# A change to a kernel

A Trainium2 kernel in Tile for eight cores. Each change is traced through the code before it is run; then its result is given, and at the end why.

## The inputs

From the reference program:

~~~python
D_MODEL = 2048
BATCH = 1
SEQ = 512
DEPTH = 1
D_MIX = D_MODEL
D_FOURIER = D_MIX // 2
N_FOURIER_GROUPS = 4
FOURIER_GROUP = D_FOURIER // N_FOURIER_GROUPS
D_MLSTM = D_MIX - D_FOURIER
N_MLSTM_HEADS = 4
HEAD_V = D_MLSTM // N_MLSTM_HEADS
HEAD_QK = HEAD_V // 2
D_QK = N_MLSTM_HEADS * HEAD_QK
N_GATES = 4 * N_MLSTM_HEADS
D_IN = D_FOURIER + 2 * D_QK + 2 * D_MLSTM + N_GATES
CHUNK = 64
D_FF = 5632
CONV_W = 3
N_MOD = 6
EPS = 1e-6
M_INIT = -1e30
kernel_name = "hybrid_fnet_mlstm_convffn_adaln_block"
_drawn_inputs = setup_float32
def setup_float32(seed: int = 0) -> dict:
    key = jax.random.key(0)
    ks = jax.random.split(key, 20)
    f32 = jnp.float32
    H = N_MLSTM_HEADS
    x = jax.random.normal(ks[0], (BATCH, SEQ, D_MODEL), f32)
    c = jax.random.normal(ks[1], (BATCH, D_MODEL), f32)
    w_ada = jax.random.normal(ks[2], (D_MODEL, N_MOD * D_MODEL), f32) * (0.5 * D_MODEL ** -0.5)
    b_ada = 0.02 * jax.random.normal(ks[3], (N_MOD * D_MODEL,), f32)
    norm1_w = 1.0 + 0.02 * jax.random.normal(ks[4], (D_MODEL,), f32)
    w_in = jax.random.normal(ks[5], (D_MODEL, D_IN), f32) * (D_MODEL ** -0.5)
    bi_f = -1.0 + 0.1 * jax.random.normal(ks[6], (H,), f32)
    bf_f = jnp.linspace(3.0, 6.0, H, dtype=f32) + 0.1 * jax.random.normal(ks[7], (H,), f32)
    bi_b = -1.0 + 0.1 * jax.random.normal(ks[8], (H,), f32)
    bf_b = jnp.linspace(3.0, 6.0, H, dtype=f32) + 0.1 * jax.random.normal(ks[9], (H,), f32)
    b_gates = jnp.concatenate([bi_f, bf_f, bi_b, bf_b])
    mlstm_norm_w = 1.0 + 0.02 * jax.random.normal(ks[10], (D_MLSTM,), f32)
    w_out = jax.random.normal(ks[11], (D_MIX, D_MODEL), f32) * (D_MIX ** -0.5)
    norm2_w = 1.0 + 0.02 * jax.random.normal(ks[12], (D_MODEL,), f32)
    w_up = jax.random.normal(ks[13], (D_MODEL, 2 * D_FF), f32) * (D_MODEL ** -0.5)
    w_conv = jax.random.normal(ks[14], (CONV_W, 2 * D_FF), f32) * (CONV_W ** -0.5)
    b_conv = 0.02 * jax.random.normal(ks[15], (2 * D_FF,), f32)
    w_down = jax.random.normal(ks[16], (D_FF, D_MODEL), f32) * (D_FF ** -0.5)
    norm_f_w = 1.0 + 0.02 * jax.random.normal(ks[17], (D_MODEL,), f32)
    return {"x": x, "c": c, "w_ada": w_ada, "b_ada": b_ada, "norm1_w": norm1_w,
            "w_in": w_in, "b_gates": b_gates, "mlstm_norm_w": mlstm_norm_w, "w_out": w_out,
            "norm2_w": norm2_w, "w_up": w_up, "w_conv": w_conv, "b_conv": b_conv,
            "w_down": w_down, "norm_f_w": norm_f_w}
def setup_float32(seed=0):
    import zlib
    import numpy as np
    out = dict(_drawn_inputs(seed))
    spreads = {}
    factors = {'norm1_w': 8.0, 'mlstm_norm_w': 27.951, 'norm2_w': 8.0, 'b_conv': 8.0, 'norm_f_w': 8.182}
    for name, (base, spread) in spreads.items():
        noise = np.random.default_rng([zlib.crc32(name.encode()), seed]).standard_normal(out[name].shape)
        drawn = base * np.exp(spread * noise) if base else spread * noise
        out[name] = __import__('jax').numpy.asarray(drawn.astype(out[name].dtype))
    for name, factor in factors.items():
        out[name] = (out[name] * factor).astype(out[name].dtype)
    return out
def setup_inputs():
    return {k: jnp.asarray(v).astype(jnp.bfloat16) for k, v in setup_float32(0).items()}
~~~

## The kernel

This version passes the check below. Parts that the changes do not touch are left out, as marked.

~~~python
import ml_dtypes
import numpy as np
import concourse.bass as bass
from concourse import mybir
BF = mybir.dt.bfloat16
F32 = mybir.dt.float32
ALU = mybir.AluOpType
ACT = mybir.ActivationFunctionType
GROUPS = [list(range(8))]
AXES = ("core_a", "core_b", "hbm")
EPS = 1e-6
P = 128
SEQ = 512
FF = 704
NCH = 11
def input_shard_spec():
    return {"w_out": (None, AXES), "w_down": (AXES, None)}
def _tables():
    t = np.arange(512)[:, None].astype(np.float64)
    s = np.arange(512)[None, :].astype(np.float64)
    ang = 2 * np.pi * ((t * s) % 512) / 512
    cs = np.concatenate([np.cos(ang)[:, 0:257], np.sin(ang)[:, 1:256]], axis=1)
# ... lines 23 to 38 left out
def kernel(tc, ins, outs):
# ... lines 40 to 43 left out
    d_f = nc.inline_tensor(f32t, "ktab_f")
    def allgather(dst, src, pat):
        with tc.collective(replica_groups=GROUPS, shared_outs=[dst], sems=1) as cc:
            (recv,) = cc.sems
            inc = cc.remote_dma_broadcast_einops(dst, src, remote_sem=recv, repeat=pat)
            cc.wait_inc(recv, inc, acquire=[dst])
    history = []
    small = []
    def load(out_, in_, depth=3, after=None):
        i = nc.sync.dma_start(out=out_, in_=in_)
        if after is not None:
            tc.add_manual_dep(
                getattr(i, "ins", i),
                after.name,
                mybir.DependencyInfo(mybir.DependencyClass.Sync, mybir.DependencyReason.DATA),
                reason="keeps the queues free for the exchange",
            )
        if len(history) >= depth:
            tc.add_manual_dep(
                getattr(i, "ins", i),
                history[-depth].name,
                mybir.DependencyInfo(mybir.DependencyClass.Sync, mybir.DependencyReason.DATA),
                reason="bounded load queue",
            )
        history.append(getattr(i, "ins", i))
        if small:
            o, s_ = small.pop(0)
            nc.sync.dma_start(out=o, in_=s_)
    def alltoall(dst, src, pat="R P S F -> S P R F"):
        with tc.collective(replica_groups=GROUPS, shared_outs=[dst], sems=1) as cc:
            (recv,) = cc.sems
            inc = cc.remote_dma_broadcast_einops(dst, src, remote_sem=recv, rearrange=pat)
            cc.wait_inc(recv, inc, acquire=[dst])
    ET = mybir.EngineType
# ... lines 78 to 83 left out
    ):
# ... lines 85 to 88 left out
        identb = kp.tile([P, 128], BF, name="identb")
        cst = kp.tile([P, 4, 512], BF, name="cst")
        cgsg = kp.tile([P, 2, 2, 256], BF, name="cgsg")
        ftab = kp.tile([P, 5, 128], F32, name="ftab")
        identf, tri_le, tri_ge = ftab[:, 0, :], ftab[:, 1, :], ftab[:, 2, :]
        ones_f = kp.tile([P, 128], F32, name="ones_f")
        ones_b = kp.tile([P, 128], BF, name="ones_b")
        eps_t = kp.tile([P, 1], F32, name="eps_t")
# ... lines 97 to 99 left out
        rt1 = kp.tile([46, 128], BF, name="rt1")
        rt2 = kp.tile([64, 128], BF, name="rt2")
        vec1 = kp.tile([P, 46], F32, name="vec1")
        vec2 = kp.tile([P, 4, NCH], F32, name="vec2")
        bg = kp.tile([P, 16], BF, name="bg")
        nfw = kp.tile([P, 256], BF, name="nfw")
        mnw = kp.tile([P, 128], BF, name="mnw")
        modv = kp.tile([P, 12], F32, name="modv")
        sc = kp.tile([P, 16, 2], BF, name="sc")
        scf = kp.tile([P, 16], F32, name="scf")
        wout = kp.tile([P, 16, 256], BF, name="wout")
        wcs = kp.tile([P, 8, 2, 256], BF, name="wcs")
        wup = kp.tile([P, 16, 1472], BF, name="wup")
        xq = kp.tile([P, 2, 8, 260], F32, name="xq")
        xo = kp.tile([P, 4, 256], BF, name="xo")
        xoT = kp.tile([P, 2, 512], BF, name="xoT")
# ... lines 116 to 129 left out
        with (
            tc.sbuf_pool(name="wada", bufs=2) as wap,
            tc.sbuf_pool(name="ph1", bufs=1) as p1,
        ):
            ada_tiles = {}
            ada_src = ins["w_ada"].rearrange("(k p) c -> p k c", p=128)
            def load_ada(i, n=4, pool=None, after=None):
                t = (pool or wap).tile([P, 16, 256], BF, name="wada")
                s = 16 // n
                for q in range(n):
                    load(
                        t[:, s * q : s * q + s, :],
                        ada_src[:, s * q : s * q + s, bass.ds(pid * 256 + i * 2048, 256)],
                        after=after if q == 0 else None,
                    )
                ada_tiles[i] = t
            def calc_ada(i):
                t = ada_tiles[i]
                ps = psm.tile([P, 2, 2], F32, name="sm")
# ... lines 149 to 160 left out
            wg = p1.tile([P, 16, 16], BF, name="wg")
            wqk = p1.tile([P, 16, 128], BF, name="wqk")
            wuvo = p1.tile([P, 16, 384], BF, name="wuvo")
            xT = p1.tile([P, 16, 512], BF, name="xT")
            pb = p1.tile([P, 4, 384], BF, name="pb")
            px_cm = tc.sbuf_pool(name="px", bufs=1)
            px = px_cm.__enter__()
            xts = []
            for i in range(4):
                if i == 2:
                    load_ada(0)
                    load_ada(1)
                xt = px.tile([P, 2048], BF, name=f"xt{i}")
                for q in range(2):
                    load(xt[:, q * 1024 : q * 1024 + 1024], ins["x"][0, i * 128 : i * 128 + 128, q * 1024 : q * 1024 + 1024])
                xts.append(xt)
            qbase = 1024 + (pid % 2) * 512 + (pid // 2) * 128
            for q in range(2):
                load(wqk[:, 8 * q : 8 * q + 8, :], wsrc[:, 8 * q : 8 * q + 8, bass.ds(qbase, 128)])
            load(wg[:], wsrc[:, :, 4096:4112])
            for q in range(2):
# ... lines 182 to 186 left out
                if q == 0:
                    load(ftab[:], d_f[:, :].rearrange("p (a c) -> p a c", a=5))
            load(cst[:], d_bf[:, 128 : 128 + 2048].rearrange("p (a c) -> p a c", a=4))
            small.append((mnw[:], ins["mlstm_norm_w"][bass.ds(pid * 128, 128)].unsqueeze(0).to_broadcast([P, 128])))
            small.append((nfw[:], ins["norm_f_w"][bass.ds(pid * 256, 256)].unsqueeze(0).to_broadcast([P, 256])))
            for q in range(4):
                src = ins["b_conv"] if q == 0 else ins["w_conv"][q - 1]
                r0 = q * NCH
                small.append((rt2[r0 : r0 + 5, :], src[bass.ds(pid * FF, 640)].rearrange("(m p) -> m p", p=128)))
                small.append((rt2[r0 + 5 : r0 + 6, 0:64], src[bass.ds(pid * FF + 640, 64)].unsqueeze(0)))
                small.append((rt2[r0 + 5 : r0 + 6, 64:128], src[bass.ds(pid * FF + 5632 + 640, 64)].unsqueeze(0)))
                small.append(
                    (rt2[r0 + 6 : r0 + 11, :], src[bass.ds(pid * FF + 5632, 640)].rearrange("(m p) -> m p", p=128))
                )
            def load_wout():
                for q in range(4):
                    load(wout[:, 4 * q : 4 * q + 4, :], ins["w_out"].rearrange("(k p) c -> p k c", p=128)[:, 4 * q : 4 * q + 4, :])
                load(cgsg[:], d_bf[:, 2176 : 2176 + 1024].rearrange("p (a t c) -> p a t c", a=2, t=2))
            upsrc = ins["w_up"].rearrange("(k p) c -> p k c", p=128)
            def load_up(c0, c1, after=None):
                for q in range(4):
                    for v in range(2):
                        load(
                            wup[:, 4 * q : 4 * q + 4, 768 * v + c0 : 768 * v + c1],
                            upsrc[:, 4 * q : 4 * q + 4, bass.ds(pid * FF + v * 5632 + c0, c1 - c0)],
                            after=after if q == 0 and v == 0 else None,
                        )
            tps = ptp.tile([P, 64], BF, name="tp")
            nc.tensor.transpose(tps[:, 0:46], rt1[:], identb[0:46, 0:46])
            nc.vector.tensor_copy(vec1[:], tps[:, 0:46])
            nc.scalar.activation(scf[:], vec1[:, 0:16], ACT.Silu)
# ... lines 218 to 220 left out
            rx = p1.tile([P, 4], F32, name="rx")
            g1 = p1.tile([P, 16], F32, name="g1")
            shl = p1.tile([P, 16, 2], BF, name="shl")
            wgf = p1.tile([P, 16, 16], F32, name="wgf")
            wg2 = p1.tile([P, 16, 32], BF, name="wg2")
            def x_tile(i):
                xt = xts[i]
                nc.scalar.activation(junk, xt[:], ACT.Square, accum_out=rx[:, i : i + 1])
                for hf in range(2):
                    tp = ptp.tile([P, 8, 128], BF, name="tp")
                    for k in range(8):
                        kk = hf * 8 + k
                        nc.tensor.transpose(tp[:, k, :], xt[:, kk * 128 : kk * 128 + 128], identb[:])
                    nc.vector.tensor_copy(xT[:, hf * 8 : hf * 8 + 8, i * 128 : i * 128 + 128], tp[:])
            x_tile(0)
            x_tile(1)
            wrm = kp.tile([P, 1], F32, name="wrm")
            nc.scalar.activation(wrm[:], eps_t[:], ACT.Sqrt)
            calc_ada(0)
            calc_ada(1)
# ... lines 241 to 243 left out
            mg = kp.tile([P, 8, 4], F32, name="mg")
            allgather(mg[:], modv[:, 0:4], "R p f -> S p R f")
            for i in range(4):
                nc.gpsimd.tensor_copy(xo[:, i, :], xts[i][:, bass.ds(pidg * 256, 256)])
            x_tile(2)
            nc.vector.scalar_tensor_tensor(
# ... lines 250 to 252 left out
                in1=vec1[:, 28:44].rearrange("p (r h) -> p r h", h=2),
                op0=ALU.add,
                op1=ALU.mult,
            )
# ... lines 257 to 260 left out
            px_cm.__exit__(None, None, None)
            pm_cm = tc.sbuf_pool(name="pm", bufs=1, reuse_waits="tile")
            pm_ = pm_cm.__enter__()
            qkh = p1.tile([P, 16, 128], BF, name="qkh")
            qkl = p1.tile([P, 16, 128], BF, name="qkl")
            def split(k0, k1):
                for k in range(k0, k1):
                    nc.scalar.mul(qkh[:, k, :], wqk[:, k, :], g1[:, k : k + 1])
                    nc.vector.scalar_tensor_tensor(
                        out=qkl[:, k, :], in0=wqk[:, k, :], scalar=g1[:, k : k + 1], in1=qkh[:, k, :], op0=ALU.mult, op1=ALU.subtract
                    )
            nc.vector.tensor_tensor(
# ... lines 273 to 276 left out
            split(0, 4)
            nc.scalar.activation(rx[:], rx[:], ACT.Sqrt, scale=1.0 / 2048, bias=eps_t[:])
            nc.vector.reciprocal(rx[:], rx[:])
            split(4, 8)
            rxd = pm_.tile([P, 4, 128], F32, name="nmd", bufs=2)
            for i in range(4):
                nc.vector.tensor_scalar(out=rxd[:, i, :], in0=identb[:], scalar1=rx[:, i : i + 1], scalar2=None, op0=ALU.mult)
            rxb = pm_.tile([P, 512], F32, name="rxb")
            split(8, 11)
            split(11, 16)
            sw = p1.tile([P, 4], F32, name="sw")
            gsh = p1.tile([P, 16], F32, name="gsh")
            gall = p1.tile([P, 4, 16], F32, name="gall")
            hdv = pidv // 2
            gsel = pm_.tile([P, 4, 4], F32, name="gsel")
            gI = [gsel[:, :, 0], gsel[:, :, 2]]
            fg = pm_.tile([P, 2, 4], F32, name="fg")
            lf = pm_.tile([P, 2, 4], F32, name="lf")
            ea = pm_.tile([P, 2, 4], F32, name="ea")
            def gates():
                pgs = psm.tile([P, 16], F32, name="sm")
                for e in range(2):
                    for k in range(16):
                        nc.tensor.matmul(
                            pgs[:],
                            lhsT=shl[:, k, e : e + 1].to_broadcast([P, 128]),
                            rhs=wg[:, k, :],
                            start=(e == 0 and k == 0),
                            stop=(e == 1 and k == 15),
                        )
                nc.vector.tensor_tensor(out=gsh[:], in0=pgs[:], in1=bg[:], op=ALU.add)
                pg = psm.tile([P, 4, 32], F32, name="sm")
                for i in range(4):
                    for k in range(16):
                        nc.tensor.matmul(
                            pg[:, i, :], lhsT=xT[:, k, i * 128 : i * 128 + 128], rhs=wg2[:, k, :], start=(k == 0), stop=(k == 15)
                        )
                nc.vector.tensor_copy(gall[:], pg[:, :, 0:16])
                nc.vector.tensor_tensor(out=gall[:], in0=gall[:], in1=pg[:, :, 16:32], op=ALU.add)
                nc.vector.tensor_tensor(out=gall[:], in0=gall[:], in1=rx[:].unsqueeze(2).to_broadcast([P, 4, 16]), op=ALU.mult)
                nc.vector.tensor_tensor(out=gall[:], in0=gall[:], in1=gsh[:].unsqueeze(1).to_broadcast([P, 4, 16]), op=ALU.add)
                nc.vector.tensor_copy(
                    gsel[:],
                    gall[:].rearrange("p i (j h) -> p i j h", h=4)[:, :, :, bass.ds(hdv, 1)].rearrange(
                        "p i j h -> p i (j h)"
                    ),
                )
                for d in range(2):
                    nc.vector.tensor_copy(fg[:, d, :], gsel[:, :, 1 + 2 * d])
            psw = None
            def shift_half(q):
                for m in range(3):
                    for k in range(8 * q, 8 * q + 8):
                        nc.tensor.matmul(
                            psw[:, q, m, :],
                            lhsT=wuvo[:, k, m * 128 : m * 128 + 128],
                            rhs=shl[:, k, :],
                            start=(k % 8 == 0),
                            stop=(k % 8 == 7),
                        )
            brow = p1.tile([P, 384], F32, name="brow")
            Fc = pm_.tile([P, 2, 4], F32, name="Fc")
            av = pm_.tile([P, 2, 4], F32, name="av")
            mrow = [pm_.tile([1, 512], F32, name=f"mrow{d}") for d in range(2)]
            emv = pm_.tile([P, 2, 4], F32, name="emv")
            nones = pm_.tile([1, 128], F32, name="nones")
            nc.vector.memset(nones[:], -1.0)
            Dm = [pm_.tile([P, 4, 512], BF, name=f"Dm{d}") for d in range(2)]
            zer = pm_.tile([P, 4], F32, name="zer")
            nc.vector.memset(zer[:], 0.0)
            ex = pm_.tile([P, 2, 4], F32, name="ex")
            vs = pm_.tile([P, 4, 128], BF, name="vs")
            def forget_sums():
                nc.vector.scalar_tensor_tensor(
                    out=lf[:], in0=fg[:], scalar=0.0, in1=ea[:], op0=ALU.min, op1=ALU.subtract
                )
                for d in range(2):
                    rev = slice(None) if d == 0 else slice(None, None, -1)
                    nc.vector.tensor_tensor_scan(
                        out=ex[:, d, rev],
                        data0=lf[:, d, rev],
                        data1=zer[:],
                        initial=0.0,
                        op0=ALU.add,
                        op1=ALU.add,
                    )
                nc.vector.tensor_tensor(out=ex[:], in0=ex[:], in1=lf[:], op=ALU.subtract)
                pf = psm.tile([P, 2, 4], F32, name="sm")
                for d, tri in enumerate((tri_le, tri_ge)):
                    nc.tensor.matmul(pf[:, d, :], lhsT=tri, rhs=lf[:, d, :], start=True, stop=False)
                    nc.tensor.matmul(pf[:, d, :], lhsT=ones_f[:], rhs=ex[:, d, :], start=False, stop=True)
                nc.vector.tensor_copy(Fc[:], pf[:])
                for d in range(2):
                    nc.vector.tensor_tensor(out=av[:, d, :], in0=gI[d], in1=Fc[:, d, :], op=ALU.subtract)
            def scan_rows(d):
                pr = ptp.tile([1, 512], F32, name="tp")
                for i in range(4):
                    nc.tensor.transpose(pr[0:1, i * 128 : i * 128 + 128], av[:, d, i : i + 1], identf)
                arow = pm_.tile([1, 512], F32, name="arow")
                nc.scalar.copy(arow[:], pr[:])
                rev = slice(None) if d == 0 else slice(None, None, -1)
                nc.vector.tensor_tensor_scan(
                    out=mrow[d][:, rev],
                    data0=arow[:, rev],
                    data1=arow[:, rev],
                    initial=-1e30,
                    op0=ALU.max,
                    op1=ALU.max,
                )
            def row_max(d):
                nmb = ptp.tile([P, 512], F32, name="tp")
                nc.tensor.matmul(nmb[:], lhsT=nones[:], rhs=mrow[d][:], start=True, stop=True)
                nmd = pm_.tile([P, 4, 128], F32, name="nmd", bufs=2)
                nmb4 = nmb[:].rearrange("p (i c) -> p i c", i=4)
                nc.vector.tensor_tensor(
                    out=nmd[:], in0=nmb4, in1=ftab[:, 3 + d, :].unsqueeze(1).to_broadcast([P, 4, 128]), op=ALU.add
                )
                for i in range(4):
                    lo, hi = ((i + 1) * 128, 512) if d == 0 else (0, i * 128)
                    if hi > lo:
                        nc.scalar.activation(Dm[d][:, i, lo:hi], nmb[:, lo:hi], ACT.Exp, bias=av[:, d, i : i + 1])
                    nc.scalar.activation(
                        Dm[d][:, i, i * 128 : i * 128 + 128], nmd[:, i, :], ACT.Exp, bias=av[:, d, i : i + 1]
                    )
                return nmb4
            def guard(d, nmb4):
                mdg = pm_.tile([P, 4, 128], F32, name="nmd", bufs=2)
                nc.vector.tensor_tensor(out=mdg[:], in0=nmb4, in1=identf.unsqueeze(1).to_broadcast([P, 4, 128]), op=ALU.mult)
                nc.vector.reduce_sum(emv[:, d, :], mdg[:], axis=mybir.AxisListType.X)
                nc.vector.tensor_tensor(out=emv[:, d, :], in0=emv[:, d, :], in1=Fc[:, d, :], op=ALU.subtract)
                nc.scalar.activation(emv[:, d, :], emv[:, d, :], ACT.Exp)
            def scale_v(k0, k1):
                for k in range(k0, k1):
                    nc.vector.tensor_scalar(
                        out=wuvo[:, k, :], in0=wuvo[:, k, :], scalar1=g1[:, k : k + 1], scalar2=None, op0=ALU.mult
                    )
            def scale_s(k0, k1):
                for k in range(k0, k1):
                    nc.scalar.mul(wuvo[:, k, :], wuvo[:, k, :], g1[:, k : k + 1])
            pq_ = pacc.tile([P, 512], F32, name="acc")
            for k in range(16):
                nc.tensor.matmul(pq_[:], lhsT=qkh[:, k, :], rhs=xT[:, k, :], start=(k == 0), stop=False)
                nc.tensor.matmul(pq_[:], lhsT=qkl[:, k, :], rhs=xT[:, k, :], start=False, stop=(k == 15))
                if k == 3:
                    psq = psm.tile([P, 2], F32, name="sm")
                    for kk in range(16):
                        nc.tensor.matmul(psq[:], lhsT=wqk[:, kk, :], rhs=shl[:, kk, :], start=(kk == 0), stop=(kk == 15))
                    nc.vector.tensor_copy(sw[:, 0:1], psq[:, 0:1])
                    nc.vector.tensor_tensor(out=sw[:, 0:1], in0=sw[:, 0:1], in1=psq[:, 1:2], op=ALU.add)
                if k == 4:
                    gates()
                    nc.scalar.activation(ea[:], fg[:], ACT.Abs)
                    nc.scalar.activation(ea[:], ea[:], ACT.Exp, scale=-1.0)
                    nc.scalar.activation(ea[:], ea[:], ACT.Ln, bias=1.0)
                    nc.scalar.activation(wrm[:], eps_t[:], ACT.Exp)
                if k == 6:
                    prx = ptp.tile([P, 512], F32, name="tp")
                    nc.tensor.matmul(prx[:], lhsT=ones_f[:], rhs=rxd[:].rearrange("p i c -> p (i c)"), start=True, stop=True)
                    nc.scalar.copy(rxb[:], prx[:])
                if k == 7:
                    for h in range(2):
                        tp = ptp.tile([P, 512], BF, name="tp")
                        for i in range(4):
                            nc.tensor.transpose(tp[:, i * 128 : i * 128 + 128], xo[:, i, h * 128 : h * 128 + 128], identb[:])
                        nc.scalar.copy(xoT[:, h, :], tp[:])
                if k == 9:
                    psw = psm.tile([P, 2, 3, 2], F32, name="sm")
                    shift_half(0)
                if k == 11:
                    forget_sums()
                if k == 12:
                    shift_half(1)
                    sw2 = p1.tile([P, 2, 3], F32, name="sw2")
                    nc.vector.reduce_sum(sw2[:], psw[:], axis=mybir.AxisListType.X)
                    nc.vector.tensor_tensor(out=sw[:, 1:4], in0=sw2[:, 0, :], in1=sw2[:, 1, :], op=ALU.add)
                    scale_v(0, 5)
                    scale_s(5, 7)
                if k == 13:
                    scan_rows(0)
                if k == 15:
                    scan_rows(1)
            qf = p1.tile([P, 512], F32, name="qf")
            qhl = p1.tile([P, 2, 512], BF, name="qhl")
            for c0 in (0, 256):
                cs_ = slice(c0, c0 + 256)
                nc.vector.tensor_tensor(out=qf[:, cs_], in0=pq_[:, cs_], in1=rxb[:, cs_], op=ALU.mult)
                nc.scalar.activation(qhl[:, 0, cs_], qf[:, cs_], ACT.Identity, bias=sw[:, 0:1])
            for c0 in (0, 256):
                cs_ = slice(c0, c0 + 256)
                nc.vector.scalar_tensor_tensor(
                    out=qhl[:, 1, cs_], in0=qf[:, cs_], scalar=sw[:, 0:1], in1=qhl[:, 0, cs_], op0=ALU.add, op1=ALU.subtract
                )
            qks = xq[:].rearrange("p n r f -> p (n r f)")[:, 0:4096].bitcast(BF).rearrange("p (r f) -> p r f", r=8)
            allgather(qks, qhl[:].rearrange("p a t -> p (a t)"), "R p f -> S p R f")
            scale_v(7, 10)
            scale_s(10, 13)
            scale_v(13, 16)
            dgbs = []
            for m in range(3):
                dgb = p1.tile([P, 128], BF, name=f"dgb{m}")
                nc.vector.tensor_scalar(out=dgb[:], in0=identb[:], scalar1=sw[:, m + 1 : m + 2], scalar2=None, op0=ALU.mult)
                dgbs.append(dgb)
            for i in range(4):
                pa = pacc.tile([P, 384], F32, name="acc")
                for k in range(16):
# ... lines 482 to 484 left out
                    if i == 0 and k == 10:
                        n0 = row_max(0)
                    if i == 1 and k == 2:
                        n1 = row_max(1)
                if i == 0:
                    pbr = ptp.tile([P, 384], F32, name="tp")
                    for m in range(3):
                        nc.tensor.matmul(pbr[:, m * 128 : m * 128 + 128], lhsT=ones_b[:], rhs=dgbs[m][:], start=True, stop=True)
                    nc.scalar.copy(brow[:], pbr[:])
                nc.vector.scalar_tensor_tensor(
                    out=pb[:, i, :], in0=pa[:], scalar=rx[:, i : i + 1], in1=brow[:], op0=ALU.mult, op1=ALU.add
                )
                if i == 1:
# ... lines 498 to 502 left out
                if i == 2:
                    qk = pm_.tile([P, 2, 2, 512], BF, name="qk")
                    hda = pida // 2
                    nc.scalar.copy(
                        qk[:, 1].rearrange("p b t -> p (b t)"),
                        qks.rearrange("p (g a) t -> p g a t", a=2)[:, bass.ds(hda, 1), 1, :].rearrange("p g t -> p (g t)"),
# ... lines 509 to 513 left out
            sh2 = kp.tile([P, 2], BF, name="sh2")
            sh2g = kp.tile([P, 8, 2], BF, name="sh2g")
            nc.vector.tensor_copy(vs[:], pb[:, :, 128:256])
            sgo = pm_.tile([P, 4, 128], F32, name="nmd", bufs=2)
            nc.scalar.activation(sgo[:], pb[:, :, 256:384], ACT.Tanh, scale=0.5)
            folds = {}
            def fold(r, engine):
                g, hf = r // 2, r % 2
                pw = (psm if r in (2, 3) else ptp).tile([P, 2, 256], F32, name="sm" if r in (2, 3) else "tp")
# ... lines 523 to 534 left out
            def fold_out(r, engine):
                if engine == "v":
                    nc.vector.tensor_copy(wcs[:, r], folds[r][:])
                else:
                    nc.scalar.copy(wcs[:, r], folds[r][:])
            Pm = Dm
            for i in range(4):
                if i == 2:
                    pf_ = ptp.tile([P, 512], F32, name="tp")
                    for t in range(4):
                        nc.tensor.matmul(pf_[:], lhsT=pb[:, t, 0:128], rhs=cst[:, t, :], start=(t == 0), stop=(t == 3))
                    fab = kp.tile([P, 512], BF, name="fab")
                    nc.scalar.copy(fab[:], pf_[:])
                    fabs = kp.tile([P, 8, 512], BF, name="fabs")
                    allgather(fabs[:], fab[:], "R p f -> S p R f")
                st = pacc.tile([P, 512], F32, name="acc")
# ... lines 551 to 570 left out
            def pv_lists(j):
                return ((0, list(range(0, j + 1))), (1, list(range(j, 4))))
            pden = psm.tile([P, 2, 4], F32, name="sm")
# ... lines 574 to 584 left out
            for j in range(4):
                pv = pacc.tile([P, 2, 128], F32, name="acc")
# ... lines 587 to 597 left out
            dn = pm_.tile([P, 2, 4], F32, name="dn")
# ... lines 599 to 601 left out
            hss = kp.tile([P, 4], F32, name="hss")
            hjk = pm_.tile([P, 128], BF, name="hjk")
            hfa = pm_.tile([P, 4, 128], F32, name="nmd", bufs=2)
# ... lines 605 to 617 left out
            hsg = kp.tile([P, 8, 4], F32, name="hsg")
# ... lines 619 to 621 left out
            hr = kp.tile([P, 4], F32, name="hr")
# ... lines 623 to 631 left out
            tph = psm.tile([P, 512], BF, name="sm")
            hsb = kp.tile([P, 512], BF, name="hsb")
            hgs = kp.tile([P, 8, 512], BF, name="hgs")
            for j in range(4):
                hg = pm_.tile([P, 128], BF, name="hg", bufs=2)
# ... lines 637 to 647 left out
            g2 = kp.tile([P, 2], F32, name="g2")
            gg = kp.tile([P, 2], F32, name="gg")
# ... lines 650 to 654 left out
        with tc.sbuf_pool(name="ph2", bufs=1, reuse_waits="tile") as p2:
            wdn = p2.tile([P, 6, 2048], BF, name="wdn")
            x1T = p2.tile([P, 2, 512], BF, name="x1T")
# ... lines 658 to 661 left out
            for n in range(2):
                ns = slice(n * 128, n * 128 + 128)
                pE = pacc.tile([P, 512], F32, name="acc")
                pO = pacc.tile([P, 512], F32, name="acc")
# ... lines 666 to 669 left out
                ev = pw.tile([P, 257], F32, name=f"ev{n}")
                nc.scalar.copy(ev[:], pE[:, 0:257])
                y = pw.tile([P, 512], F32, name=f"y{n}")
# ... lines 673 to 678 left out
                z_ = pw.tile([P, 512], F32, name=f"yg{n}")
# ... lines 680 to 682 left out
            tps = ptp.tile([P, 64], BF, name="tp")
# ... lines 684 to 686 left out
            ssq = p2.tile([P, 4], F32, name="ssq")
            ssg = p2.tile([P, 8, 4], F32, name="ssg")
# ... lines 689 to 694 left out
            with tc.collective(replica_groups=GROUPS, shared_outs=[xgs[0], xgs[1], ssg[:]], sems=3) as cc:
                incs = []
                for n in range(2):
                    ns = slice(n * 128, n * 128 + 128)
                    pm1 = pacc.tile([P, 512], F32, name="acc")
                    for r in range(8):
                        nc.tensor.matmul(pm1[:], lhsT=wout[:, 8 + r, ns], rhs=hgs[:, r, :], start=(r == 0), stop=(r == 7))
                    pay = pw.tile([P, 512], BF, name=f"pay{n}")
# ... lines 703 to 711 left out
                    sq = pw.tile([P, 512], BF, name=f"sq{n}")
                    nc.scalar.activation(sq[:], x1T[:, n, :], ACT.Square)
                    sqs.append(sq)
                pss = psm.tile([P, 4], F32, name="sm")
# ... lines 716 to 728 left out
            act = pt.tile([P, 6, 512], BF, name="act")
            nc.vector.memset(act[0:64, 5, :], 0.0)
            def up_w(k, m):
                if m < 5:
                    return wup[:, k, m * 128 : m * 128 + 128]
                if m > 5:
                    return wup[:, k, 768 + (m - 6) * 128 : 768 + (m - 5) * 128]
                return wup[:, k, 640:768]
            pbt = psm.tile([P, NCH], F32, name="sm")
            def beta(m):
                for k in range(16):
                    nc.tensor.matmul(
                        pbt[:, m : m + 1],
                        lhsT=up_w(k, m),
                        rhs=sh2g[:, k // 2, k % 2 : k % 2 + 1],
                        start=(k == 0),
                        stop=(k == 15),
                    )
            pus = {}
            up_last = [None]
            def up_mm(m, n):
                if m not in pus:
                    pus[m] = pacc.tile([P, 512], F32, name="acc")
                for r in range(8):
                    up_last[0] = nc.tensor.matmul(
                        pus[m][:], lhsT=up_w(2 * r + n, m), rhs=xgs[n][:, r, :], start=(n == 0 and r == 0), stop=(n == 1 and r == 7)
                    )
            first = (0, 6, 1, 7)
            cb = p2.tile([P, NCH], F32, name="cb")
            z = p2.tile([P, NCH, 514], BF, name="z")
            nc.vector.tensor_add(cb[:], vec2[:, 1, :], vec2[:, 2, :])
            nc.vector.tensor_add(cb[:], cb[:], vec2[:, 3, :])
            def conv_consts(ranges):
                for a, b in ranges:
                    for m in range(a, b):
                        beta(m)
                for a, b in ranges:
                    nc.vector.tensor_tensor(out=cb[:, a:b], in0=cb[:, a:b], in1=pbt[:, a:b], op=ALU.mult)
                    nc.vector.tensor_add(cb[:, a:b], cb[:, a:b], vec2[:, 0, a:b])
                    nc.scalar.mul(z[:, a:b, 0:514:513], pbt[:, a:b].unsqueeze(2).to_broadcast([P, b - a, 2]), -1.0)
# ... lines 769 to 771 left out
            def load_down(after):
                nc.gpsimd.memset(wdn[0:64, 5, :], 0.0)
                for k in range(5):
                    for q in range(2):
                        load(
                            wdn[:, k, q * 1024 : q * 1024 + 1024],
                            ins["w_down"][k * 128 : k * 128 + 128, q * 1024 : q * 1024 + 1024],
                            after=after if k == 0 and q == 0 else None,
                        )
                load(wdn[64:128, 5, :], ins["w_down"][640:704, :])
            r2 = p2.tile([P, 4], F32, name="r2")
# ... lines 783 to 785 left out
            dg2 = p2.tile([P, 4, 128], F32, name="dg2")
            for i in range(4):
                nc.vector.tensor_scalar(out=dg2[:, i, :], in0=identf, scalar1=r2[:, i : i + 1], scalar2=None, op0=ALU.mult)
            r2b = p2.tile([P, 512], F32, name="r2b")
            def unpack(m):
                nc.vector.tensor_tensor(out=z[:, m, 1:513], in0=pus[m][:], in1=r2b[:], op=ALU.mult)
            def conv(m):
                t1 = pt.tile([P, 512], F32, name="t1", bufs=2)
# ... lines 794 to 799 left out
                u = pt.tile([P, 512], BF, name="u", bufs=2)
# ... lines 801 to 805 left out
            def finish_tile(m):
                u = conv(m)
                if m < 5:
                    sil[m] = pt.tile([P, 512], BF, name="sa", bufs=2)
                    nc.scalar.activation(sil[m][:], u[:], ACT.Silu)
                elif m == 5:
                    s5 = pt.tile([P, 512], BF, name="sa", bufs=2)
                    nc.scalar.activation(s5[64:128, :], u[0:64, :], ACT.Silu)
                    nc.vector.tensor_tensor(out=act[64:128, 5, :], in0=s5[64:128, :], in1=u[64:128, :], op=ALU.mult)
                else:
                    nc.vector.tensor_tensor(out=act[:, m - 6, :], in0=sil[m - 6][:], in1=u[:], op=ALU.mult)
            for x, m in enumerate(first):
                up_mm(m, 1)
                if x == 0:
                    prb = ptp.tile([P, 512], F32, name="tp")
# ... lines 821 to 825 left out
                    for q in range(2):
                        t = pt.tile([P, 8, 256], BF, name="stg", bufs=2)
# ... lines 828 to 839 left out
            x1t = p2.tile([P, 4, 256], BF, name="x1t")
            for n in range(2):
                tp = ptp.tile([P, 512], BF, name="tp")
# ... lines 843 to 845 left out
            g2r = p2.tile([P, 256], F32, name="g2r")
            def gate2_row():
                calc_ada(5)
                pgr = psm.tile([P, 256], F32, name="sm")
                for h in range(2):
                    dg = p2.tile([P, 128], F32, name=f"dg{h}")
                    nc.vector.tensor_scalar(
                        out=dg[:], in0=identf, scalar1=modv[:, 10 + h : 11 + h], scalar2=None, op0=ALU.mult
                    )
                    nc.tensor.matmul(pgr[:, h * 128 : h * 128 + 128], lhsT=ones_f[:], rhs=dg[:], start=True, stop=True)
                nc.scalar.copy(g2r[:], pgr[:])
# ... lines 857 to 874 left out
            def down_mm(i, pd, c, ks, first_, last_):
                for n, k in enumerate(ks):
                    nc.tensor.matmul(
                        pd[:],
                        lhsT=act[:, k, i * 128 : i * 128 + 128],
                        rhs=wdn[:, k, c * 512 : c * 512 + 512],
                        start=(first_ and n == 0),
                        stop=(last_ and n == len(ks) - 1),
                    )
            def down_evac(i, pd, c):
                dst = stgs[i][:, 2 * c : 2 * c + 2, :].rearrange("p s c -> p (s c)")
                if c != 3:
                    nc.scalar.copy(dst, pd[:])
                else:
                    nc.vector.tensor_copy(dst, pd[:])
            def exchange(i):
                rst = pt.tile([P, 8, 256], BF, name="rst", bufs=2)
                alltoall(rst[:], stgs[i][:])
                return rst
            def reduce(i, rst):
                if i == 3:
                    pq = psm.tile([P, 256], F32, name="sm")
                    for r in range(8):
                        nc.tensor.matmul(pq[:], lhsT=identb[:], rhs=rst[:, r, :], start=(r == 0), stop=(r == 7))
                else:
                    ta = pt.tile([P, 512], F32, name="t1", bufs=2)
                    tb = pt.tile([P, 512], F32, name="t1", bufs=2)
# ... lines 902 to 908 left out
                x2 = pt.tile([P, 256], F32, name="x2", bufs=2)
                nc.vector.tensor_tensor(out=x2[:], in0=(pq[:] if i == 3 else pq), in1=g2r[:], op=ALU.mult)
                nc.vector.tensor_tensor(out=x2[:], in0=x2[:], in1=x1t[:, i, :], op=ALU.add)
                fp = pt.tile([P, 129], F32, name="fp", bufs=2)
                jk = pt.tile([P, 256], BF, name="jk", bufs=2)
                fss = pt.tile([P, 1], F32, name="fss", bufs=2)
# ... lines 915 to 918 left out
            def gather(i, fp):
                fr = pt.tile([P, 8, 129], F32, name="fr", bufs=2)
                allgather(fr[:], fp[:], "R p f -> S p R f")
                return fr
            def emit(i, fr):
                rr = pt.tile([P, 1], F32, name="rr", bufs=2)
                nc.vector.reduce_sum(
                    rr[:], fr[:, :, 128:129].rearrange("p r o -> p (r o)"), axis=mybir.AxisListType.X
                )
                nc.scalar.activation(rr[:], rr[:], ACT.Sqrt, scale=1.0 / 2048, bias=eps_t[:])
                nc.vector.reciprocal(rr[:], rr[:])
                ot = pt.tile([P, 8, 256], BF, name="ot", bufs=2)
                nc.vector.tensor_scalar(out=ot[:], in0=fr[:, :, 0:128].bitcast(BF), scalar1=rr[:], scalar2=None, op0=ALU.mult)
                nc.sync.dma_start(
                    out=out[0, i * 128 : i * 128 + 128, :], in_=ot[:].rearrange("p r c -> p (r c)")
                )
            early = (0, 1, 2, 3, 5)
            rst = fr = None
            for i in range(4):
                stgs[i] = pt.tile([P, 8, 256], BF, name="stg", bufs=2)
                if i == 0:
                    pds = [pacc.tile([P, 512], F32, name="acc") for c in range(4)]
# ... lines 941 to 945 left out
                else:
                    for c in range(4):
                        pd = pacc.tile([P, 512], F32, name="acc")
# ... lines 949 to 961 left out
~~~

## The check

Each version is built for the chip and then run in the instruction-level simulator with its race detector on. The run must end, and the outputs must be finite and agree with the reference within bounds. A version can fail by a data race, a semaphore race, a deadlock, NaN or inf, wrong values, a read of memory that it has not written, or a refusal by the build. The simulator fills memory that was never written with NaN and refuses most reads of bytes that still belong to an earlier tile. Tile gives a tile its slot at its first write; tiles of one tag take their slots in the order in which the code first writes them, while other ready work may be reordered; a deadlock over slots is found when the kernel is built.

## Change 1, to the kernel above

~~~diff
--- before.py
+++ after.py
@@ -184,7 +184,7 @@
                         wuvo[:, 8 * q : 8 * q + 8, b * 128 : b * 128 + 128],
                         wsrc[:, 8 * q : 8 * q + 8, bass.ds(pid * 128 + c0, 128)],
                     )
-                if q == 0:
+                if q == 1:
                     load(ftab[:], d_f[:, :].rearrange("p (a c) -> p a c", a=5))
             load(cst[:], d_bf[:, 128 : 128 + 2048].rearrange("p (a c) -> p a c", a=4))
             small.append((mnw[:], ins["mlstm_norm_w"][bass.ds(pid * 128, 128)].unsqueeze(0).to_broadcast([P, 128])))
@@ -232,6 +232,10 @@
                         kk = hf * 8 + k
                         nc.tensor.transpose(tp[:, k, :], xt[:, kk * 128 : kk * 128 + 128], identb[:])
                     nc.vector.tensor_copy(xT[:, hf * 8 : hf * 8 + 8, i * 128 : i * 128 + 128], tp[:])
+            def warm(n, src):
+                t = pacc.tile([P, 512], F32, name="acc")
+                for _ in range(n):
+                    nc.tensor.matmul(t[:], lhsT=identb[:], rhs=src, start=True, stop=True)
             x_tile(0)
             x_tile(1)
             wrm = kp.tile([P, 1], F32, name="wrm")
@@ -258,6 +262,7 @@
             nc.vector.tensor_copy(shv[:, :, :, 0], mg[:, :, 0:2])
             nc.vector.tensor_tensor(out=shv[:, :, :, 1], in0=mg[:, :, 0:2], in1=shv[:, :, :, 0], op=ALU.subtract)
             x_tile(3)
+            warm(4, xts[0][:, 0:512])
             px_cm.__exit__(None, None, None)
             pm_cm = tc.sbuf_pool(name="pm", bufs=1, reuse_waits="tile")
             pm_ = pm_cm.__enter__()
@@ -269,20 +274,20 @@
                     nc.vector.scalar_tensor_tensor(
                         out=qkl[:, k, :], in0=wqk[:, k, :], scalar=g1[:, k : k + 1], in1=qkh[:, k, :], op0=ALU.mult, op1=ALU.subtract
                     )
+            split(0, 4)
+            nc.scalar.activation(rx[:], rx[:], ACT.Sqrt, scale=1.0 / 2048, bias=eps_t[:])
+            nc.vector.reciprocal(rx[:], rx[:])
+            split(4, 8)
             nc.vector.tensor_tensor(
                 out=wgf[:], in0=wg[:], in1=g1[:].unsqueeze(2).to_broadcast([P, 16, 16]), op=ALU.mult
             )
             nc.vector.tensor_copy(wg2[:, :, 0:16], wgf[:])
             nc.vector.tensor_tensor(out=wg2[:, :, 16:32], in0=wgf[:], in1=wg2[:, :, 0:16], op=ALU.subtract)
-            split(0, 4)
-            nc.scalar.activation(rx[:], rx[:], ACT.Sqrt, scale=1.0 / 2048, bias=eps_t[:])
-            nc.vector.reciprocal(rx[:], rx[:])
-            split(4, 8)
+            rxb = pm_.tile([P, 512], F32, name="rxb")
+            split(8, 11)
             rxd = pm_.tile([P, 4, 128], F32, name="nmd", bufs=2)
             for i in range(4):
                 nc.vector.tensor_scalar(out=rxd[:, i, :], in0=identb[:], scalar1=rx[:, i : i + 1], scalar2=None, op0=ALU.mult)
-            rxb = pm_.tile([P, 512], F32, name="rxb")
-            split(8, 11)
             split(11, 16)
             sw = p1.tile([P, 4], F32, name="sw")
             gsh = p1.tile([P, 16], F32, name="gsh")
@@ -423,38 +428,17 @@
                         nc.tensor.matmul(psq[:], lhsT=wqk[:, kk, :], rhs=shl[:, kk, :], start=(kk == 0), stop=(kk == 15))
                     nc.vector.tensor_copy(sw[:, 0:1], psq[:, 0:1])
                     nc.vector.tensor_tensor(out=sw[:, 0:1], in0=sw[:, 0:1], in1=psq[:, 1:2], op=ALU.add)
-                if k == 4:
+                if k == 9:
                     gates()
-                    nc.scalar.activation(ea[:], fg[:], ACT.Abs)
-                    nc.scalar.activation(ea[:], ea[:], ACT.Exp, scale=-1.0)
-                    nc.scalar.activation(ea[:], ea[:], ACT.Ln, bias=1.0)
-                    nc.scalar.activation(wrm[:], eps_t[:], ACT.Exp)
-                if k == 6:
+                if k == 12:
                     prx = ptp.tile([P, 512], F32, name="tp")
                     nc.tensor.matmul(prx[:], lhsT=ones_f[:], rhs=rxd[:].rearrange("p i c -> p (i c)"), start=True, stop=True)
                     nc.scalar.copy(rxb[:], prx[:])
-                if k == 7:
-                    for h in range(2):
-                        tp = ptp.tile([P, 512], BF, name="tp")
-                        for i in range(4):
-                            nc.tensor.transpose(tp[:, i * 128 : i * 128 + 128], xo[:, i, h * 128 : h * 128 + 128], identb[:])
-                        nc.scalar.copy(xoT[:, h, :], tp[:])
-                if k == 9:
+                if k == 13:
                     psw = psm.tile([P, 2, 3, 2], F32, name="sm")
                     shift_half(0)
-                if k == 11:
-                    forget_sums()
-                if k == 12:
-                    shift_half(1)
-                    sw2 = p1.tile([P, 2, 3], F32, name="sw2")
-                    nc.vector.reduce_sum(sw2[:], psw[:], axis=mybir.AxisListType.X)
-                    nc.vector.tensor_tensor(out=sw[:, 1:4], in0=sw2[:, 0, :], in1=sw2[:, 1, :], op=ALU.add)
                     scale_v(0, 5)
-                    scale_s(5, 7)
-                if k == 13:
-                    scan_rows(0)
-                if k == 15:
-                    scan_rows(1)
+                    scale_s(5, 8)
             qf = p1.tile([P, 512], F32, name="qf")
             qhl = p1.tile([P, 2, 512], BF, name="qhl")
             for c0 in (0, 256):
@@ -468,23 +452,42 @@
                 )
             qks = xq[:].rearrange("p n r f -> p (n r f)")[:, 0:4096].bitcast(BF).rearrange("p (r f) -> p r f", r=8)
             allgather(qks, qhl[:].rearrange("p a t -> p (a t)"), "R p f -> S p R f")
-            scale_v(7, 10)
-            scale_s(10, 13)
-            scale_v(13, 16)
-            dgbs = []
-            for m in range(3):
-                dgb = p1.tile([P, 128], BF, name=f"dgb{m}")
-                nc.vector.tensor_scalar(out=dgb[:], in0=identb[:], scalar1=sw[:, m + 1 : m + 2], scalar2=None, op0=ALU.mult)
-                dgbs.append(dgb)
             for i in range(4):
                 pa = pacc.tile([P, 384], F32, name="acc")
                 for k in range(16):
                     nc.tensor.matmul(
                         pa[:], lhsT=xT[:, k, i * 128 : i * 128 + 128], rhs=wuvo[:, k, :], start=(k == 0), stop=(k == 15)
                     )
-                    if i == 0 and k == 10:
+                    if i == 0 and k == 7:
+                        shift_half(1)
+                        scale_v(8, 13)
+                        scale_s(13, 16)
+                        sw2 = p1.tile([P, 2, 3], F32, name="sw2")
+                        nc.vector.reduce_sum(sw2[:], psw[:], axis=mybir.AxisListType.X)
+                        nc.vector.tensor_tensor(out=sw[:, 1:4], in0=sw2[:, 0, :], in1=sw2[:, 1, :], op=ALU.add)
+                        nc.scalar.activation(ea[:], fg[:], ACT.Abs)
+                        nc.scalar.activation(ea[:], ea[:], ACT.Exp, scale=-1.0)
+                        nc.scalar.activation(ea[:], ea[:], ACT.Ln, bias=1.0)
+                        nc.scalar.activation(wrm[:], eps_t[:], ACT.Exp)
+                        for h in range(2):
+                            tp = ptp.tile([P, 512], BF, name="tp")
+                            for t in range(4):
+                                nc.tensor.transpose(tp[:, t * 128 : t * 128 + 128], xo[:, t, h * 128 : h * 128 + 128], identb[:])
+                            nc.vector.tensor_copy(xoT[:, h, :], tp[:])
+                    dgbs = []
+                    for m in range(3):
+                        dgb = p1.tile([P, 128], BF, name=f"dgb{m}")
+                        nc.vector.tensor_scalar(out=dgb[:], in0=identb[:], scalar1=sw[:, m + 1 : m + 2], scalar2=None, op0=ALU.mult)
+                        dgbs.append(dgb)
+                    if i == 1 and k == 6:
+                        forget_sums()
+                    if i == 1 and k == 13:
+                        scan_rows(0)
+                    if i == 2 and k == 2:
+                        scan_rows(1)
+                    if i == 2 and k == 8:
                         n0 = row_max(0)
-                    if i == 1 and k == 2:
+                    if i == 3 and k == 0:
                         n1 = row_max(1)
                 if i == 0:
                     pbr = ptp.tile([P, 384], F32, name="tp")
@@ -494,7 +497,7 @@
                 nc.vector.scalar_tensor_tensor(
                     out=pb[:, i, :], in0=pa[:], scalar=rx[:, i : i + 1], in1=brow[:], op0=ALU.mult, op1=ALU.add
                 )
-                if i == 1:
+                if i == 3:
                     guard(0, n0)
                     guard(1, n1)
                 if i == 0:
~~~

### Trace

1. The diff, hunk by hunk.
   - `load(ftab[:], ...)` moves from `q == 0` to `q == 1`.
   - `warm(n, src)` is added: one `pacc` tile, tag `acc`, [P,512] F32, and n matmuls.
   - `warm(4, xts[0][:, 0:512])` goes in before `px_cm.__exit__`.
   - `split`, the `wg2` group and `rxd` are reordered.
   - In the `pq_` loop, `gates()` moves to k=9, `prx` to k=12, and `shift_half(0)` with the first scalings to k=13. The `ea` chain, `xoT`, `forget_sums`, `shift_half(1)`, `sw2` and `scan_rows` leave the loop.
   - In the `pa` loop these return at later points, the `dgb` block sits inside the k loop, and `row_max` moves to i=2 and i=3.
   - `guard` moves from i=1 to i=3.

2. `ftab`: is it read before its load? Its readers (`identf`, `tri_le`, `tri_ge`, mask planes 3 and 4) come in `scan_rows`, `forget_sums`, `row_max` and later. The load is still written once, in program order before all of them, and Tile tracks that dependency. Each `load` pops at most one entry of `small`; the number of loads is unchanged. Closed.

3. `warm`: are the operands legal? `lhsT=identb[:]` is [128,128] bf16, `src` is [128,512] bf16 in SBUF, and the output is 512 fp32 columns, one 2 KiB bank, which is the one-matmul limit in the Trainium skill's PSUM page. Each matmul has `start=True`, so nothing accumulates on stale bits. No one reads the tile, and its release depends only on these matmuls, so the next `acc` tile, `pq_`, can follow. `xts[0]` was loaded and used by `x_tile(0)`, and `warm` stands before the exit of `px`. The pool `pm` opens with `reuse_waits="tile"`, and the matmuls are recorded readers of `xts[0]`. No unordered reuse appears.

4. The reordered preparation: `split(0, 4)` needs `g1` and `wqk`, and the `wg2` group needs `wg` and `g1`. The printed `g1` user `split` follows the unchanged production of `g1`. `rxd` is built after `reciprocal(rx[:], rx[:])`. `gates()` at k=9 reads `wg2`, `shl`, `xT`, `rx`, `bg`, all earlier. `prx` at k=12 reads `rxd` and writes `rxb`, and `qf` reads `rxb` only after the loop. Nothing is read too early here.

5. Scaling of `wuvo`: does a half get scaled before its unscaled read, or used before scaling? At k=13, `shift_half(0)` reads k 0..7, then `scale_v(0, 5)` and `scale_s(5, 8)` cover 0..4 and 5..7. In the `pa` loop with i=0, matmuls k=0..7 read scaled slices. After the matmul of k=7, `shift_half(1)` reads 8..15 unscaled, then `scale_v(8, 13)` and `scale_s(13, 16)` cover 8..12 and 13..15. The matmul of k=8 follows and reads a scaled slice. i=1..3 see all 16 scaled once. The values match the earlier arrangement.

6. PSUM tags: `psw` (tag `sm`) is first written at k=13 and last read by `reduce_sum` at i=0, k=7. The printed `sm` tiles before it are `psq`, `pgs`, `pg`; the next is `pf` at i=1, k=6, written after that read. `psw` halves use disjoint columns; each (q, m) group is complete before the next opens, so a later start clearing bits costs no partial sum. No cycle arises.

7. `tp` tags: `nmb` of `row_max(0)` lives from i=2, k=8 and that of `row_max(1)` from i=3, k=0, both until the guards after i=3. The `pr` tiles and `pbr` are written and drained before them. No printed `tp` tile is first written between the two; formerly `pbr` fell between them, with `n0` also live. The pressure is no greater. Some lines at i=0, i=1 and i=2 are left out, but they are unchanged.
   The `nmd` order with two slots begins `rxd`, nmd0, nmd1, mdg0, mdg1. nmd1 takes the slot of `rxd`, last read at k=12; mdg0 takes the slot of nmd0 after its activations. It closes.

8. The gate chain: `fg` is written by `gates()` at k=9, `ea` is computed at i=0, k=7, `forget_sums` reads it at i=1, k=6, `scan_rows(0)` and `(1)` read `av` at i=1, k=13 and i=2, k=2, and `row_max` reads `mrow` after each. `guard` reads `Fc` and `n0`, `n1` last. Order holds. `xoT` is now copied by VectorE from a bf16 PSUM tile to SBUF, a legal read.

9. The `dgb` block: at which indentation does it stand? `dgbs = []` is level with `if i == 0 and k == 7:`, not inside it. It therefore runs for every (i, k), 64 times, three `dgb` tiles each.
   First trip, i=0, k=0: `scalar1=sw[:, m + 1 : m + 2]` reads columns 1, 2, 3 of `sw`. Who wrote them? Before this, the only writes are `nc.vector.tensor_copy(sw[:, 0:1], psq[:, 0:1])` and the add into `sw[:, 0:1]`, column 0 alone. Columns 1:4 are written only by `out=sw[:, 1:4]`, at i=0, k=7, seven trips later.

10. Could scheduling bring that write forward? The trips k=0..6 read `sw[:, 1:4]` in program order before the write, so the write has a write-after-read dependency on them. Tile cannot place it first. So 21 VectorE instructions, m=0..2 for k=0..6, read bytes no instruction has filled. `sw` is a `p1` tile allocated once, so no earlier generation supplied them under this name.

11. Does the fault reach an output? At k=7 the block runs after `sw[:, 1:4]` is written, so from k=7 on the tiles are sound, and `pbr` after k=15 uses the list of k=15. The unset scalars would fill the first seven trips' `dgb` tiles with NaN, but no one reads those tiles. The outputs could stay finite and right; the reads themselves remain.

12. Slots of `dgb`: with `bufs=1`, each new tile waits for the former. The dead ones have only their writer; the one of k=15, i=0 also has the `pbr` matmul, which precedes i=1, k=0. No deadlock, only wasted work. Three [P,128] bf16 slots are unchanged in size.

13. Weighing: the scaling, tags and pool hand-over close. One fault is certain on every schedule: the `tensor_scalar` at i=0, k=0 takes `sw[:, 1:2]` as its scalar before any write. The check counts such a VectorE read of unwritten memory as a failure even when the result is discarded. NaN on the way is its consequence and ranks behind it. The forecast is a failure by reading never-written memory.

Verdict before the run: it reads memory that it has not written, or goes out of bounds (chance of passing: 4 in 100).

### Result

The version read memory that it had not written, or went out of bounds.

~~~text
concourse.bass_interp.WorkerFailure: Worker process crashed during simulation: 1 (exit code 1), 2 (exit code 1), 3 (exit code 1), 4 (exit code 1), 5 (exit code 1), 6 (exit code 1), 7 (exit code 1), 8 (exit code 1)
Worker 1 raised RuntimeError: Attempt to read data for sbuf tensor sw_457 (id: 53) accessed memory that's uninitialized
(The other workers' errors are in this exception's `raised`, and on stderr.)
~~~

## Trying a fix

Steps 9 and 10 found this: Worker 1's uninitialized `sw_457` is `sw`, whose columns 1:4 the `dgb` scalars read from k=0. The repair must build `dgbs` after `sw[:, 1:4]` is written; indenting the block into the i=0, k=7 branch does so, and builds it once.

~~~diff
--- before.py
+++ after.py
@@ -475,9 +475,9 @@
                                 nc.tensor.transpose(tp[:, t * 128 : t * 128 + 128], xo[:, t, h * 128 : h * 128 + 128], identb[:])
                             nc.vector.tensor_copy(xoT[:, h, :], tp[:])
-                    dgbs = []
-                    for m in range(3):
-                        dgb = p1.tile([P, 128], BF, name=f"dgb{m}")
-                        nc.vector.tensor_scalar(out=dgb[:], in0=identb[:], scalar1=sw[:, m + 1 : m + 2], scalar2=None, op0=ALU.mult)
-                        dgbs.append(dgb)
+                        dgbs = []
+                        for m in range(3):
+                            dgb = p1.tile([P, 128], BF, name=f"dgb{m}")
+                            nc.vector.tensor_scalar(out=dgb[:], in0=identb[:], scalar1=sw[:, m + 1 : m + 2], scalar2=None, op0=ALU.mult)
+                            dgbs.append(dgb)
                     if i == 1 and k == 6:
                         forget_sums()
~~~

The three scalars now follow the write of `sw[:, 1:4]` in program order, so each read has a producer. `pbr` still finds three tiles after the i=0 loop, and no later trip replaces them. Tile count and SBUF space do not grow. The remaining risk is a second fault the stop hid; the printed orders show none. Chance of passing: 90 in 100.

The patched version passed the check.

The run confirms that with the five lines in the branch no uninitialized read is left, and it showed no second fault in the simulator; the patched version was not run on a chip. The patch cures the fault. It gives up only the repeated builds; of their tiles only those of i=0, k=15 were read, by the `pbr` matmuls, which now read the same values from the one build at k=7. The block could also stand under the later `if i == 0:`, before `pbr`. No run tested the other hunks alone.

## Why change 1 failed

The deciding rule is the check's own: a VectorE read of never-written SBUF memory fails, whether or not its result is used. Before the change the `dgb` loop stood after the `pq_` loop, whose k == 12 branch had already written `sw[:, 1:4]`.

Only the checker objects. On a chip (not run) the early tiles would hold meaningless values, but each later trip replaces `dgbs`, and the only reader, the `pbr` matmul, uses the tiles from i=0, k=15, built from written scalars.

The trace in hindsight. Step 9 decided it by taking the indentation of `dgbs = []` literally and asking who writes columns 1 to 3 of `sw`; step 10 closed the escape by reordering. The recounts of both steps hold. Step 6's list of the printed `sm` tiles before `psw` leaves out `ps`, which `calc_ada(0)` and `calc_ada(1)` write earlier, and this does not change the verdict. Step 7 rests partly on left-out lines for the `tp` tiles, and says so. The pass of the patched version bears out, for the simulator only, what the trace concluded about the moved scaling, the `tp` and `nmd` slots and the later `guard`, since all of these stand in it unchanged. Step 11's remark that the outputs could stay right was not tested by a run.

To carry over. When a block moves into a nested loop beside a guarded branch that writes its operand, check from the indentation which trips run it, and whether the operand's columns are written before the first of them, even if the early results are discarded.
